# A change to a kernel

A Trainium2 kernel in raw Bass. Each change is traced through the code before it is run; then its result is given, and at the end why.

## The inputs

From the reference program:

~~~python
D_MODEL = 1024
BATCH = 1
SEQ = 256
DEPTH = 2
MEM_LEN = 256
N_EVEN = (DEPTH + 1) // 2
N_ODD = DEPTH // 2
MIX_WIDTH = D_MODEL
A_WIDTH = MIX_WIDTH // 2
A_CONV = 3
B_WIDTH = MIX_WIDTH - A_WIDTH
POOL_WINDOWS = (2, 4, 8, 16)
B_GROUP = B_WIDTH // len(POOL_WINDOWS)
IN_COLS = 3 * A_WIDTH + B_WIDTH
C_CONV = 31
XATTN_HEADS = 4
XATTN_HEAD_DIM = D_MODEL // XATTN_HEADS
D_FF = ((8 * D_MODEL // 3 + 255) // 256) * 256
N_EXPERTS = 8
TOP_K = 2
D_FF_EXPERT = 7 * D_MODEL // 2
EPS = 1e-6
DEPTH_2 = 1
CHUNK = 64
Q_BLOCK = 128
MEM_HEADS = 4
MEM_DIM = D_MODEL // MEM_HEADS
FOX_DIM = 64
FOX_W = D_MODEL // 4
FOX_HEADS = FOX_W // FOX_DIM
DIFF_QK_DIM = 32
DIFF_V_DIM = 2 * DIFF_QK_DIM
DIFF_W = D_MODEL // 4
DIFF_HEADS = DIFF_W // DIFF_V_DIM
HGRN_DIM = 128
HGRN_W = D_MODEL - FOX_W - DIFF_W
HGRN_HEADS = HGRN_W // HGRN_DIM
MIX_W = FOX_W + DIFF_W + HGRN_W
IN_SIZES = (FOX_W, FOX_W, FOX_W, FOX_HEADS, DIFF_W, DIFF_W, DIFF_W, HGRN_W, HGRN_W, HGRN_W, HGRN_W)
def setup_inputs(seed=0):
    out = dict(first_inputs(seed))
    for name, value in second_inputs(seed + 1).items():
        if name != "x":
            out[name + "_2"] = value
    return out
def setup_inputs(seed=0):
    import zlib
    import numpy as np
    out = dict(_drawn_inputs(seed))
    spreads = {}
    factors = {'xa_norm': 5.349,
     'lam_q2_2': 4.048,
     'lam_k2_2': 6.62,
     'diff_norm_g_2': 10.045,
     'hgrn_norm_g_2': 8.0,
     'fox_fb_2': 3.204,
     'lam_q1_2': 5.918,
     'lam_k1_2': 2.672}
    for name, (base, spread) in spreads.items():
        noise = np.random.default_rng([zlib.crc32(name.encode()), seed]).standard_normal(out[name].shape)
        drawn = base * np.exp(spread * noise) if base else spread * noise
        out[name] = jnp.asarray(drawn.astype(out[name].dtype))
    for name, factor in factors.items():
        out[name] = (out[name] * factor).astype(out[name].dtype)
    return out
~~~

## The kernel

This version passes the check below. Parts that the changes do not touch are left out, as marked.

~~~python
from contextlib import ExitStack
import numpy as np
import concourse.bass as bass
from concourse import mybir
F32 = mybir.dt.float32
F32R = mybir.dt.float32r
I32 = mybir.dt.int32
ALU = mybir.AluOpType
ACT = mybir.ActivationFunctionType
X = mybir.AxisListType.X
P = 128
T = 256
HALVES = T // P
D = 1024
KC = D // P
PANEL = 512
HALF = KC * PANEL // 2
SLOTS = 3
SPLITS = 3
# ... lines 20 to 25 left out
TAPS_ON_PE = 2
# ... lines 27 to 79 left out
def _unit(name, weight, c0, n, columns, src, layer=0):
# ... lines 81 to 83 left out
    src = "memory" if tag == "B" else "x"
# ... lines 85 to 121 left out
MOES = {
# ... lines 123 to 145 left out
def program(nc, ins, const_in, out):
    ctx = ExitStack()
    with ctx:
# ... lines 149 to 151 left out
        def S(name):
            if name not in sems:
                sems[name] = ctx.enter_context(nc.semaphore(name))
            return sems[name]
        ring = sb("ring", [P, 7, HALF])
        w_high = sb("w_high", [P, SPLITS, HALF], F32R)
        w_low = sb("w_low", [P, SPLITS, HALF], F32R)
        parts = sb("parts", [P, 3 * KC * P], F32R)
        x_high, x_low = (parts[:, i * D:(i + 1) * D].rearrange("p (k t) -> p k t", t=P) for i in range(2))
        h_high, h_low = (parts[:, 2 * D + i * 512:2 * D + (i + 1) * 512].rearrange("p (k t) -> p k t", t=P) for i in range(2))
        const = sb("const", [P, RESIDENT])
        H = sb("H", [P, HALVES, D])
        XS = sb("XS", [P, HALVES, D])
# ... lines 165 to 172 left out
        ps = ctx.enter_context(nc.psum_tensor("ps", [P, 8, 512], F32))
# ... lines 174 to 178 left out
        def w_(off, *shape):
            n = int(np.prod(shape))
            v = work[:, off:off + n]
            if len(shape) == 2:
                return v.rearrange("p (a b) -> p a b", b=shape[1])
            if len(shape) == 3:
                return v.rearrange("p (a b c) -> p a b c", b=shape[1], c=shape[2])
            return v
# ... lines 187 to 195 left out
        def vec(name, r=0):
            a = VEC_AT[name] + r
            return cols[:, a:a + 1]
# ... lines 199 to 206 left out
        ssq, var, std, rstd, rstd16 = sm(2), sm(2), sm(2), sm(2), sm(2)
# ... lines 208 to 228 left out
        RK = gates[:, 72:106].rearrange("p (a e) -> p a e", e=17)
        CBS = gates[:, 106:118].rearrange("p (a e) -> p a e", e=6)
        GS = gates[:, 118:122]
# ... lines 232 to 253 left out
        FACTOR = {"ffn": (w_(1024, T), w_(1280, 2, P)), "gate": (w_(4352, T), w_(4608, 2, P))}
# ... lines 255 to 295 left out
        landed, landed_count = [], {}
# ... lines 297 to 323 left out
        def wait_panel(eng, i):
            s, v = landed[i]
            eng.wait_ge(S(f"landed{s}"), v)
# ... lines 327 to 348 left out
        def moe_sem(k, name):
            return S(f"moe{k}_{name}")
        @block.sync
        def _(sync):
            def load(i, wait):
# ... lines 354 to 356 left out
                for where, src in pieces:
# ... lines 358 to 362 left out
                    sync.dma_start(dst, src).then_inc(S(f"landed{slot(i)}"), 16)
            def experts(k, source):
                c = MOES[k]
                slots, halves = c["slots"], stream(c)
                sync.sem_inc(moe_sem(k, "split"), slots)
                def group(g, turn):
                    for j, (kind, chunk, half) in enumerate(halves):
                        sync.wait_ge(moe_sem(k, "split"), turn * len(halves) + (j + 1))
                        src = source(kind, g, chunk, half)
                        dst = ring[:, j % slots, :].rearrange("p (k n) -> p k n", n=src.shape[2])
                        sync.dma_start(dst, src).then_inc(moe_sem(k, f"landed{j % slots}"), 16)
# ... lines 374 to 376 left out
                turns = sync.value_load(count[0:1, k - 1:k], min_val=c["groups"], max_val=2 * c["groups"])
# ... lines 378 to 382 left out
                if k == 1:
                    sync.wait_ge(moe_sem(k, "split"), turns * len(halves) + slots)
            last = {0: 0, 1: 10, 2: 14, 3: 36, 4: 46}
            n_dense = moe1_panel
            sync.dma_start(H[:, :, :], ins["x"][0].rearrange("(a p) d -> p a d", p=P)).then_inc(S("x_loaded"), 16)
# ... lines 388 to 412 left out
        def _(pool):
# ... lines 414 to 424 left out
            def memory(turns, name):
                pool.wait_ge(S("turned"), 4 * turns)
                pool.dma_start(XS[:, :, :], ins[name][0].rearrange("(a p) d -> p a d", p=P)).then_inc(S("memory_loaded"), 16)
            loads = {0: 0, 1: 0}
            def row(b, src):
                if loads[b]:
                    pool.wait_ge(S(f"brow{b}_used"), loads[b])
                loads[b] += 1
                pool.dma_start(brow[:, b, :], src).then_inc(S(f"brow{b}_loaded"), 16)
            def expert_rows(k, source, ready, value, dst):
                pool.wait_ge(S(ready), value)
                pool.dma_start(row_store[k].rearrange("(a p) d -> p a d", p=P), source[:, :, :]).then_inc(S("rows_stored"), 16)
                if k == 2:
                    pool.wait_ge(S("xs_ready"), 6)
# ... lines 439 to 443 left out
                turns = pool.value_load(count[0:1, k - 1:k], min_val=MOES[k]["groups"], max_val=2 * MOES[k]["groups"])
                with pool.Fori(0, turns) as it:
                    pool.wait_ge(moe_sem(k, "outputs_by_act"), it + 1)
                    pool.sem_inc(S("rows_asked"), 1)
                    pool.indirect_dma_start(sums[k], bass.IndirectOffsetOnAxis(add_at[:, 0:1], 0), expert_out[:, :], None,
                                            compute_op=ALU.add).then_inc(moe_sem(k, "rows_added"), 16)
                    pool.wait_ge(moe_sem(k, "rows_wanted"), it + 1)
                    pool.sem_inc(S("rows_asked"), 1)
                    pool.indirect_dma_start(expert_in[:, :], None, row_store[k], bass.IndirectOffsetOnAxis(rows_at[:, 0:1], 0))\
                        .then_inc(moe_sem(k, "rows_loaded"), 16)
                pool.wait_ge(moe_sem(k, "rows_added"), turns * 16 + 16)
                pool.sem_inc(S("rows_asked"), 1)
# ... lines 456 to 488 left out
            pool.dma_start(out[0].rearrange("(a p) d -> p a d", p=P), H[:, :, :]).then_inc(S("levels_loaded"), 16)
            pool.wait_ge(S("levels_loaded"), 32)
        @block.tensor
        def _(pe):
# ... lines 493 to 763 left out
            memory_projections("B", "xs_ready", 3)
# ... lines 765 to 789 left out
            def route(k, ready, value, src):
# ... lines 791 to 794 left out
                E, G = MOES[k]["experts"], MOES[k]["groups"]
# ... lines 796 to 816 left out
                mm(ps[:, 5, 16:16 + G], ONES, SEL[:, 1, 0:G], start=False, stop=True).then_inc(S("ranks_ready"), 1)
            def experts(k, x):
# ... lines 819 to 834 stand in the diff
                        last = mm(ps[:, 7, 0:FILLED + 1], PR[:, tc, :], CBS[:, tc, :], start=(tc == 0), stop=(tc == 1))
                    last.then_inc(moe_sem(k, "rows_found"), 1)
                def turn_rows(turn):
# ... lines 838 to 840 left out
                    last.then_inc(moe_sem(k, "gathered"), 1)
                def turn_picks():
                    pe.wait_ge(S("last_picked"), k)
                    for tc in range(2):
                        last = nc.tensor.transpose(ps[:, 7, T + tc * P:T + (tc + 1) * P], PR[:, tc, :], IDENT)
# ... lines 846 to 855 left out
                        .then_inc(S("scattered"), 1)
                pe.sem_inc(moe_sem(k, "read"), SPLITS)
# ... lines 858 to 864 stand in the diff
                        for fb in range(4):
                            last = nc.tensor.transpose(ps[:, 4, fb * P:(fb + 1) * P], HID[:, fb, :], IDENT)
                        last.then_inc(moe_sem(k, "hidden_turned"), 1)
                    for j, (kind, ch, half) in enumerate(halves):
                        pe.wait_ge(moe_sem(k, "split"), it * N + (j + 1 + NS))
                        wh, wl = w_high[:, j % SPLITS, :], w_low[:, j % SPLITS, :]
                        if j == N - 4:
                            turn_rows(it + 1)
                        if j == N - 3:
                            turn_hidden(C - 1)
                        if kind == "down":
                            if half == 0:
                                if ch == 0:
                                    pe.wait_ge(moe_sem(k, "outputs_by_act"), it + 1)
                                pe.wait_ge(moe_sem(k, "hidden_split"), it * C + (ch + 1))
# ... lines 880 to 886 left out
                        else:
                            bank = 0 if kind == "gate" else 1
                            if half == 0:
                                pe.wait_ge(moe_sem(k, "silu" if kind == "gate" else "gated"), it * C + (ch + 1))
                            for f in range(4):
                                kc, o = 4 * half + f, f * PANEL
                                last = product(ps[:, bank, :], (x_high[:, kc, :], x_low[:, kc, :]),
                                               (wh[:, o:o + PANEL], wl[:, o:o + PANEL]),
                                               start=(kc == 0), stop=(kc == KC - 1))
                        last.then_inc(moe_sem(k, "read"), 1)
                        for t in range(C - 1):
                            if j == chunk_at(t) + 5:
# ... lines 899 to 904 stand in the diff
                pe.wait_ge(S("added"), 4 * k)
            route(1, None, None, None)
            experts(1, XS)
            turn(H, "h_ready", 1)
# ... lines 909 to 914 left out
            def fox_scores():
                evicted("fqk")
                for tc in range(2):
                    for place, h in enumerate(HEAD_ORDER):
# ... lines 919 to 925 left out
                        else:
                            o = ps[:, 5 + place // 2, place % 2 * T:place % 2 * T + T]
                            mm(o, q, FQK[p0:p0 + 64, 2 + h // 2, :], start=True, stop=False)
# ... lines 929 to 935 stand in the diff
                        p0, keys = 64 * (h % 2) + 32 * which, (tc + 1) * P
                        n, bank = (P, 4 + 3 * (place // 2)) if tc == 0 else (T, 5 + place // 2)
# ... lines 938 to 944 stand in the diff
                for place in range(4):
# ... lines 946 to 998 left out
            project("fqk", first=True)
# ... lines 1000 to 1006 stand in the diff
            turn_map(1)
            project("dqk", halves=(1,))
            attend_map(1, FV)
            turn_keys()
# ... lines 1011 to 1017 stand in the diff
            diff_scores(1)
# ... lines 1019 to 1027 left out
            attend_map(2, DV)
            evicted("hf")
# ... lines 1030 to 1036 stand in the diff
                if lv + 2 < 8:
                    level_spans(lv + 2)
# ... lines 1039 to 1049 left out
            turn(XS, "xs_ready", 5)
# ... lines 1051 to 1053 left out
            attention("C", 2, H, "h_ready", 2)
            route(2, "h_ready", 3, H)
            experts(2, H)
        @block.scalar
        def _(act):
            A = nc.scalar.activation
            n_ = {"sq": 0, "sqrt": 0, "turn": 0, "high": 0, "ln": 0}
# ... lines 1061 to 1073 left out
            def layer_norm(src=H):
# ... lines 1075 to 1082 left out
            def rms(src, ready, n, junk=XS, shared=True):
                squares(src, ready, n, junk, shared)
                root()
            def columns(dst, gain, banks=(4, 5)):
                n_["turn"] += 1
                act.wait_ge(S("turned"), 4 * n_["turn"] - 2)
                for kc in range(4):
                    src = ps[:, 4 + kc // 2, kc % 2 * T:kc % 2 * T + T]
                    if gain is None:
                        last = A(dst[:, kc, :], src, ACT.Copy)
                    else:
                        last = A(dst[:, kc, :], src, ACT.Copy, scale=vec(gain[0], gain[1] + kc))
                    if kc % 2:
                        last.then_inc(S("columns_by_act"), 1)
            def columns_high(gain, half=None):
                if half != 1:
                    n_["turn"] += 1
                for kc in range(KC) if half is None else range(4 * half, 4 * half + 4):
# ... lines 1101 to 1103 left out
                    if gain is None:
                        last = A(XT_high[:, kc, :], src, ACT.Copy)
# ... lines 1106 to 1109 left out
            def highs(end):
                while n_["high"] < end:
                    q = n_["high"]
                    wait_panel(act, pieces_split[q][0])
                    if q >= SPLITS:
                        act.wait_ge(S("parts_read"), q - SPLITS + 1)
                    A(half_tile(q, w_high), half_source(q), ACT.Copy).then_inc(S("parts_high"), 1)
# ... lines 1117 to 1121 left out
            def take_columns(name, dst):
                u = UNIT[name]
                unit_ready(act, u)
                A(dst, PAIRS[u % 2].rearrange("p a (b t) -> p (a b) t", t=T), ACT.Copy).then_inc(S(f"unit_read{u % 2}"), 1)
# ... lines 1126 to 1133 left out
            def map_columns(n):
                act.wait_ge(S("probs_turned"), n)
                A(MAPS_T[n][0], ps[:, 4:6, :].rearrange("p a (b t) -> p (a b) t", t=T), ACT.Copy).then_inc(S("probsT_by_act"), 1)
# ... lines 1137 to 1157 left out
            def attention(tag, a, gain, ready):
                def softmax_pair(p):
                    for tc in range(2):
                        act.wait_ge(S("pair_bias"), 4 * a + 2 * p + tc + 1)
                        for g in range(2):
                            j = 4 * tc + 2 * p + g
                            last = A(PROB[:, tc, 2 * p + g, :], ps[:, 4 + 2 * p + tc, g * T:g * T + T], ACT.Exp, bias=nbias[:, j:j + 1],
                                     scale=(1.0 / 16 if tag == "C" else rstd16[:, tc:tc + 1]), accum_out=den[:, j:j + 1])
# ... lines 1166 to 1200 left out
            A(cols[:, 0:VEC_ROWS], ps[:, 0, 0:VEC_ROWS], ACT.Copy).then_inc(S("cols_ready"), 1)
# ... lines 1202 to 1211 left out
            for g in range(4):
                last = A(w_(10240, KC, T)[:, 4 + g, :], ps[:, 4 + g // 2, g % 2 * T:g % 2 * T + T], ACT.Copy,
                         scale=vec("ev_pool_scale", g))
# ... lines 1215 to 1220 left out
            rms(H, "h_updated", 2)
            act.wait_ge(S("small_loaded"), 16 * 10)
            A(router_parts[1][:, :, 0:8], router1, ACT.Copy)
            A(router_parts[2][:, :, 0:16], router, ACT.Copy).then_inc(S("router_by_act"), 1)
# ... lines 1225 to 1241 left out
            rms(H, "ffn_added", 2, junk=w_(6144, HALVES, D))
            highs(halves_to("value0"))
            for j in range(2):
# ... lines 1245 to 1247 left out
                for b in range(4):
                    last = A(w_(2304, 4, T)[:, b, :], w_(3328, 4, T)[:, b, :], ACT.Sigmoid, bias=vec("od_pw1_b", 8 + 4 * j + b))
# ... lines 1250 to 1255 left out
            for b in range(TAPS_ON_PE):
                for k in range(CONV):
# ... lines 1258 to 1260 left out
                    A(w_(5376, DIAGONALS, P)[:, i % DIAGONALS, :], IDENT, ACT.Copy,
                      scale=vec("od_dw_w", KC * k + KC - TAPS_ON_PE + b)).then_inc(S("diagonal_ready"), 1)
            act.wait_ge(S("diagonal_used"), TAPS_ON_PE * CONV)
            for b in range(TAPS_ON_PE):
                kc = KC - TAPS_ON_PE + b
                last = A(w_(2304, KC, T)[:, kc, :], ps[:, 4 + b, 0:T], ACT.Identity, bias=vec("od_dw_b", kc))
# ... lines 1267 to 1269 left out
            for kc in range(KC):
                A(w_(0, KC, T)[:, kc, :], w_(2304, KC, T)[:, kc, :], ACT.Silu, scale=vec("od_ln_g", kc), bias=vec("od_ln_b", kc))
                last = A(XT_high[:, kc, :], w_(2304, KC, T)[:, kc, :], ACT.Silu, scale=vec("od_ln_g", kc), bias=vec("od_ln_b", kc))
                if kc % 2:
# ... lines 1274 to 1287 stand in the diff
                def outputs(turn):
                    act.wait_ge(moe_sem(k, "read"), turn * N + SPLITS)
                    act.wait_ge(moe_sem(k, "rows_added"), turn * 16 + 16)
                    A(expert_out.rearrange("p (a n) -> p a n", a=2), ps[:, 2:4, :], ACT.Copy).then_inc(moe_sem(k, "outputs_by_act"), 1)
# ... lines 1292 to 1301 stand in the diff
                    def hidden_high(ch):
                        act.wait_ge(moe_sem(k, "hidden_turned"), it * C + (ch + 1))
                        A(h_parts[ch % 2][0], ps[:, 4, :].rearrange("p (k t) -> p k t", t=P), ACT.Copy)\
                            .then_inc(moe_sem(k, "hidden_high"), 1)
                    for j in range(N):
                        if j == EMPTY_AT:
                            outputs(it)
                        for ch in range(C):
                            if j == chunk_at(ch) + 4:
                                silu(ch)
                            if j == chunk_at(ch) + 8:
                                hidden_high(ch)
# ... lines 1314 to 1322 stand in the diff
                E = MOES[k]["experts"]
                A(LOGIT_ROWS[0:2 * E, :], ps[0:2 * E, 4, 0:T], ACT.Copy).then_inc(S("logit_rows"), 1)
            columns_high(("od_norm_moe", 0), 0)
            columns_high(("od_norm_moe", 0), 1)
            squares(H, "h_updated", 4, XS, True)
            logit_rows(1)
# ... lines 1329 to 1334 stand in the diff
            layer_norm()
            highs(halves_to("fqk", 1))
# ... lines 1337 to 1343 left out
            A(FQK[:, 0:2, :], PAIRS[u % 2][:, 0, :].rearrange("p (b t) -> p b t", t=T), ACT.Copy, scale=0.125)
            A(FQK[:, 2:4, :], PAIRS[u % 2][:, 1, :].rearrange("p (b t) -> p b t", t=T), ACT.Copy).then_inc(S(f"unit_read{u % 2}"), 1)
# ... lines 1346 to 1348 left out
            step(A(ffa, ffa, ACT.Exp, scale=-1.0))
# ... lines 1350 to 1356 left out
            step(A(LF, LF, ACT.Exp, scale=-1.0))
            A(LF, LF, ACT.Ln, bias=1.0).then_inc(S("log1p_ready"), 1)
            A(KR, PAIRS[u % 2], ACT.Sigmoid, scale=-1.0).then_inc(S("recurrent_keys"), 1)
# ... lines 1360 to 1364 left out
            A(KH, ps[:, 4:6, :].rearrange("p a (b t) -> p (a b) t", t=T), ACT.Copy).then_inc(S("keys_columns"), 1)
# ... lines 1366 to 1396 left out
            layer_norm()
            columns_high(None)
# ... lines 1399 to 1404 stand in the diff
        def _(dve):
            V = nc.vector
            step = Steps(dve, S("vector_step"))
            n_ = {"sq": 0, "rt": 0, "xs": 0, "turn": 0, "act": 0, "halves": 0, "ln": 0, "b0": 0, "b1": 0}
            MUL, ADD, SUB = ALU.mult, ALU.add, ALU.subtract
            def rsqrt(dst=None, src=None):
                n_["rt"] += 1
                dve.wait_ge(S("deviation_ready"), n_["rt"])
                step(V.reciprocal(dst if dst is not None else rstd, src if src is not None else std))
            def factor(junk=XS):
                n_["sq"] += 1
                step(V.tensor_tensor_reduce(out=junk[:, 1, :], in0=H[:, 1, :], in1=H[:, 1, :], scale=1.0, scalar=0.0,
# ... lines 1417 to 1419 left out
            def factor_rows(name):
                row, rows = FACTOR[name]
                for tc in range(2):
                    last = V.tensor_scalar(rows[:, tc, :], ONES, rstd[:, tc:tc + 1], None, MUL)
# ... lines 1424 to 1427 left out
            def rms(src, dst, eps, gain=None):
                n_["sq"] += 1
                if src is H:
                    step(V.tensor_tensor_reduce(out=dst[:, 1, :], in0=src[:, 1, :], in1=src[:, 1, :], scale=1.0, scalar=0.0,
# ... lines 1432 to 1435 left out
                g = None if gain is None else row(gain)
                for tc in range(2):
                    if gain is None:
                        last = V.tensor_scalar(dst[:, tc, :], src[:, tc, :], rstd[:, tc:tc + 1], None, MUL)
                    else:
                        last = V.scalar_tensor_tensor(dst[:, tc, :], src[:, tc, :], rstd[:, tc:tc + 1], g, MUL, MUL)
                if gain is not None:
                    use_row(gain, last)
                    dve.sem_inc(S("xs_ready"), 1)
                else:
                    last.then_inc(S("xs_ready"), 1)
            def columns(dst, gain):
# ... lines 1448 to 1450 left out
                for kc in range(4, 8):
# ... lines 1452 to 1454 left out
                    else:
                        last = V.tensor_scalar(dst[:, kc, :], src, vec(gain[0], gain[1] + kc), None, MUL)
                    if kc % 2:
                        last.then_inc(S("columns_by_vector"), 1)
            def columns_low(gain, half=None):
                if half != 1:
                    n_["turn"] += 1
                for kc in range(KC) if half is None else range(4 * half, 4 * half + 4):
# ... lines 1463 to 1465 left out
                    src, high = ps[:, 4 + kc // 2, kc % 2 * T:kc % 2 * T + T], XT_high[:, kc, :].bitcast(F32)
                    if gain is None:
                        last = V.tensor_tensor(XT_low[:, kc, :], src, high, SUB)
                    else:
                        last = V.scalar_tensor_tensor(XT_low[:, kc, :], src, vec(gain[0], gain[1] + kc), high, MUL, SUB)
# ... lines 1471 to 1500 left out
            def use_row(b, last):
                last.then_inc(S(f"brow{b}_used"), 1)
                dve.wait_ge(S(f"brow{b}_used"), n_[f"b{b}"])
            def row(b):
                n_[f"b{b}"] += 1
                dve.wait_ge(S(f"brow{b}_loaded"), 16 * n_[f"b{b}"])
                return brow[:, b, :]
            def layer_norm(signal, src=H):
# ... lines 1509 to 1524 left out
                dve.sem_inc(S(signal), 1)
# ... lines 1526 to 1542 left out
            def map_scores(tc):
# ... lines 1544 to 1546 left out
            def attention(tag, a, gain):
# ... lines 1548 to 1568 left out
                def attended_low(h):
                    dve.wait_ge(S("attended_high"), 4 * a + h + 1)
                    V.tensor_tensor(XT_low[:, 2 * h:2 * h + 2, :], ps[:, 4 + h, :].rearrange("p (b t) -> p b t", t=T),
                                    XT_high[:, 2 * h:2 * h + 2, :].bitcast(F32), SUB).then_inc(S("attended_low"), 1)
# ... lines 1573 to 1651 left out
            dve.sem_inc(S("pooled"), 1)
# ... lines 1653 to 1660 left out
            dve.sem_inc(S("h_updated"), 1)
            attention("A", 0, ("xa_norm", 0))
            dve.sem_inc(S("h_updated"), 1)
# ... lines 1664 to 1681 left out
            def ffn_hidden(f):
# ... lines 1683 to 1688 left out
                V.tensor_tensor(f_parts(FL), F, f_parts(FH).bitcast(F32), SUB).then_inc(S("ffn_hidden_split"), 1)
# ... lines 1690 to 1721 left out
            for j in range(2):
# ... lines 1723 to 1730 left out
                dve.sem_inc(S("gate_scaled"), 1)
# ... lines 1732 to 1739 left out
                for b in range(4):
                    last = V.scalar_tensor_tensor(inner[:, b, :], inner[:, b, :], vec("od_pw1_b", 4 * j + b),
# ... lines 1742 to 1744 left out
                if j == 0:
                    rms(XS, XS, EPS)
                    lows(halves_to("value1"))
            columns(XT, ("xa_norm_mem", 8))
            for k in range(CONV):
                for kc in range(KC - TAPS_ON_PE):
                    wv = vec("od_dw_w", KC * k + kc)
                    if k == 0:
                        last = V.tensor_scalar(CO[:, kc, :], HC[:, kc, 0:T], wv, vec("od_dw_b", kc), MUL, ADD)
# ... lines 1754 to 1756 left out
            dve.sem_inc(S("features_by_vector"), 1)
# ... lines 1758 to 1761 left out
            step(V.tensor_tensor(CO, CO, rep(MEAN), SUB))
# ... lines 1763 to 1767 left out
            for kc in range(KC):
# ... lines 1769 to 1771 left out
                last = V.tensor_tensor(XT_low[:, kc, :], SQ[:, kc, :], XT_high[:, kc, :].bitcast(F32), SUB)
# ... lines 1773 to 1775 left out
            b = row(0)
            use_row(0, V.tensor_tensor(H[:, :, :], H[:, :, :], b.rearrange("p (a n) -> p a n", a=1).broadcast_to([P, 2, D]), ADD))
# ... lines 1778 to 1783 left out
            dve.sem_inc(S("h_updated"), 1)
            attention("B", 1, ("xa_norm", 8))
            dve.sem_inc(S("h_updated"), 1)
            def first_best(values, a, n, best, pick, tmp):
# ... lines 1788 to 1790 left out
                step(V.tensor_tensor(tmp, values, v3(best), ALU.is_equal))
                step(V.tensor_tensor(tmp, tmp, iom, MUL))
                step(V.tensor_reduce(VI[:, 0:a], tmp, X, ALU.min))
                step(V.tensor_tensor(pick, iom, v3(VI[:, 0:a]), ALU.is_equal))
            def remove(values, pick):
                step(V.scalar_tensor_tensor(values, pick, -REMOVED, values, MUL, ADD))
            def ranks(k):
                c = MOES[k]
                G, M = c["groups"], c["members"]
                dve.wait_ge(S("ranks_ready"), k)
                r = ps[:, 5, 0:16].rearrange("p (a e) -> p a e", e=8)[:, :, 0:G]
                step(V.scalar_tensor_tensor(RK[:, :, 0:G], r, 1.0, SEL[:, :, 0:G], ADD, MUL))
                step(V.tensor_scalar(RK[:, :, 0:G], RK[:, :, 0:G], -1.0, None, ADD))
                V.tensor_scalar(RK[:, :, G:2 * G], RK[:, :, 0:G], -float(P), None, ADD)
                V.memset(RK[:, :, 2 * G:2 * G + 1], -1.0)
                V.memset(CB[:, :, 2 * G * M:(2 * G + 1) * M], 0.0)
                V.tensor_copy(CB[:, :, G * M:2 * G * M], CB[:, :, 0:G * M])
# ... lines 1808 to 1813 stand in the diff
                N, NS = len(halves), c["slots"]
                PR, HID, SG = w_(0, 2, P), w_(1536, PANEL), w_(2048, PANEL)
                iota = c_("iota")
                def pick(turn):
                    for tc in range(2):
                        V.tensor_copy(CBS[:, tc, 0:M], CB[:, tc, bass.ds(turn * M, M)])
                        last = V.tensor_scalar(PR[:, tc, :], iota, RK[:, tc, bass.ds(turn, 1)], None, ALU.is_equal)
                    last.then_inc(moe_sem(k, "picked"), 1)
                def pick_last(turn):
# ... lines 1823 to 1830 stand in the diff
                def places():
                    V.tensor_scalar(next_at[:, :], ps[:, 7, FILLED:FILLED + 1], UNFILLED, SPARE, ADD, ALU.min)
# ... lines 1833 to 1844 left out
                def outputs_low():
                    dve.wait_ge(S("last_outputs"), k)
                    V.tensor_tensor(y_low.rearrange("p (a n) -> p a n", a=2), ps[:, 2:4, :],
                                    y_high.bitcast(F32).rearrange("p (a n) -> p a n", a=2), SUB)\
                        .then_inc(S("outputs_by_vector"), 1)
                def add(i):
                    dve.wait_ge(S("scattered"), 4 * (k - 1) + (i + 1))
                    d = dst[:, i // 2, i % 2 * 512:(i % 2 + 1) * 512]
# ... lines 1853 to 1864 stand in the diff
                        m = ch // c["chunks"]
                        V.scalar_tensor_tensor(HID, ps[:, 1, :], GS[:, m:m + 1], SG, MUL, MUL).then_inc(moe_sem(k, "gated"), 1)
                    def hidden_low(ch):
                        dve.wait_ge(moe_sem(k, "hidden_high"), it * C + (ch + 1))
                        V.tensor_tensor(h_parts[ch % 2][1], ps[:, 4, :].rearrange("p (k t) -> p k t", t=P),
                                        h_parts[ch % 2][0].bitcast(F32), SUB).then_inc(moe_sem(k, "hidden_split"), 1)
                    for j in range(N):
                        if j == PICK_AT:
                            pick(it + 1)
                        if j == MOVE_AT:
                            move_places(it)
                        if j == ROWS_AT + 3:
                            rows_wanted(it + 1)
# ... lines 1878 to 1880 left out
                            if j == chunk_at(ch) + 8:
                                hidden_low(ch)
# ... lines 1883 to 1891 stand in the diff
                dve.wait_ge(S("rows_back"), 16 * k)
                for i in range(4):
                    add(i)
                dve.wait_ge(S("added"), 4 * k)
            columns_low(("od_norm_moe", 0), 1)
            factor()
            dve.wait_ge(S("const_loaded"), 16)
            step(V.tensor_scalar(IOM, c_("iota")[:, 0:16], -99.0, None, ADD))
# ... lines 1900 to 1912 left out
            step(V.tensor_tensor(SEL, e8(O0), e8(O1), ADD))
            dve.sem_inc(S("chosen"), 1)
# ... lines 1915 to 1925 stand in the diff
            r3 = lambda t, n: t.rearrange("p (a n) -> p a n", n=1).broadcast_to([P, 2, n])
# ... lines 1927 to 1930 left out
            experts(1, H)
            dve.sem_inc(S("moe_done"), 1)
# ... lines 1933 to 1936 left out
            g = row(1)
            for tc in range(2):
                last = V.scalar_tensor_tensor(H[:, tc, :], H[:, tc, :], rstd[:, tc:tc + 1], g, MUL, MUL)
            use_row(1, last)
# ... lines 1941 to 1949 left out
            step(V.tensor_tensor(nlam, lame[:, 1:2], lame[:, 0:1], SUB))
# ... lines 1951 to 1961 left out
            step(V.tensor_tensor(logf_fox, logf_fox, ffa, SUB))
            V.tensor_scalar(minus_logf, logf_fox, -1.0, None, MUL).then_inc(S("fox_log"), 1)
# ... lines 1964 to 1974 stand in the diff
                step(last)
# ... lines 1976 to 1983 left out
            V.scalar_tensor_tensor(LF, PAIRS[u % 2], 0.0, LF, ALU.min, SUB).then_inc(S(f"unit_read{u % 2}"), 1)
            lows(halves_to("dv"))
            dve.wait_ge(S("small_attended"), 1)
            V.tensor_copy(XS[:, :, 0:256], ps[:, 7, :].rearrange("p (a n) -> p a n", a=2)).then_inc(S("small_read"), 1)
# ... lines 1988 to 1991 left out
            lows(halves_to("hq"))
# ... lines 1993 to 1999 stand in the diff
                                                      mask, MUL, ADD)
                return last
            step(masked_map(0))
            dve.sem_inc(S("diff_map"), 1)
# ... lines 2004 to 2006 left out
            use_row(0, masked_map(1))
            dve.sem_inc(S("diff_map"), 1)
# ... lines 2009 to 2041 left out
            lows(halves_to("hg"))
# ... lines 2043 to 2049 stand in the diff
                V.tensor_scalar(dss, dss, 1.0 / d, LN_EPS, MUL, ADD).then_inc(S("variance_ready"), 1)
            def head_scale(src, d, gain, extra):
# ... lines 2052 to 2061 left out
            for lv in range(8):
# ... lines 2063 to 2065 left out
                if lv == 3:
                    head_variance(h4(OD), h4(XS[:, :, 512:768]), 64)
# ... lines 2068 to 2076 left out
            V.tensor_tensor(OH, OH, HG, MUL).then_inc(S("xs_ready"), 1)
            dve.wait_ge(S("xs_ready"), 5)
# ... lines 2079 to 2092 left out
            V.tensor_scalar(XS[:, :, :], H[:, :, :], ALPHA, None, MUL).then_inc(S("xs_ready"), 1)
# ... lines 2094 to 2104 left out
            dve.sem_inc(S("chosen"), 1)
# ... lines 2106 to 2120 left out
            dve.sem_inc(S("moe_done"), 1)
# ... lines 2122 to 2141 left out
~~~

## The check

Each version is built for the chip and then run in the instruction-level simulator with its race detector on. The run must end, and the outputs must be finite and agree with the reference within bounds. A version can fail by a data race, a semaphore race, a deadlock, NaN or inf, wrong values, a read of memory that it has not written, or a refusal by the build. The simulator fills memory that was never written with NaN and refuses most reads of bytes that still belong to an earlier tile.

## Change 1, to the kernel above

~~~diff
--- before.py
+++ after.py
@@ -819,16 +819,17 @@
                 c = MOES[k]
                 M, NS, C, halves = c["members"], c["slots"], c["members"] * c["chunks"], stream(c)
                 N = len(halves)
-                PR, HID = w_(0, 2, P), w_(1536, 4, P)
+                PR, PR_SCALED, HID = w_(0, 2, P), w_(256, 2, P), w_(1536, 4, P)
                 def gather(turn):
                     pe.wait_ge(moe_sem(k, "picked"), turn + 1)
                     for tc in range(2):
                         mm(ps[:, 7, 0:FILLED + 1], PR[:, tc, :], CBS[:, tc, :], start=(tc == 0), stop=(tc == 1))
                     for kc in range(KC):
                         for tc in range(2):
-                            last = mm(ps[:, 5 + kc // 4, kc % 4 * P:kc % 4 * P + P], x[:, tc, kc * P:(kc + 1) * P],
-                                      PR[:, tc, :], start=(tc == 0), stop=(tc == 1))
-                    last.then_inc(moe_sem(k, "gathered"), 1)
+                            last = mm(ps[:, kc // 2, kc % 2 * P:kc % 2 * P + P], H[:, tc, kc * P:(kc + 1) * P],
+                                      (PR_SCALED if k == 1 else PR)[:, tc, :], start=(tc == 0), stop=(tc == 1))
+                        if kc % 2:
+                            last.then_inc(S("first_gathered"), 1)
                 def find_rows(turn):
                     pe.wait_ge(moe_sem(k, "picked"), turn + 1)
                     for tc in range(2):
@@ -858,7 +859,7 @@
                 gather(0)
                 pe.wait_ge(S("turns_ready"), k)
                 turns = pe.value_load(count[0:1, k - 1:k], min_val=c["groups"], max_val=2 * c["groups"])
-                with pe.Fori(0, turns) as it:
+                def a_turn(it):
                     pe.wait_ge(moe_sem(k, "gathered_split"), it + 1)
                     def turn_hidden(ch):
                         pe.wait_ge(moe_sem(k, "gated"), it * C + (ch + 2))
@@ -899,6 +900,9 @@
                                 turn_hidden(t)
                         if j == ROWS_AT:
                             find_rows(it + 1)
+                a_turn(0)
+                with pe.Fori(1, turns) as it:
+                    a_turn(it)
                 turn_picks()
                 for i in range(4):
                     scatter(i)
@@ -929,7 +933,7 @@
                             mm(o[:, 0:P], first, upto, start=False, stop=False)
                             mm(o[:, P:T], first, ones, start=False, stop=False)
                             last = mm(o[:, P:T], second, upto, start=False, stop=True)
-                    last.then_inc(S("fox_scores"), 1)
+                    last.then_inc(S("map_scores"), 1)
             def diff_scores(which):
                 for tc in range(2):
                     for place, h in enumerate(HEAD_ORDER):
@@ -938,7 +942,7 @@
                         o = ps[:, bank, place % 2 * n:place % 2 * n + n]
                         last = mm(o, DQK[p0:p0 + 32, h // 2, tc * P:(tc + 1) * P], DQK[p0:p0 + 32, 2 + h // 2, 0:keys],
                                   start=True, stop=True)
-                    last.then_inc(S("diff_scores"), 1)
+                    last.then_inc(S("map_scores"), 1)
             def turn_map(n):
                 first, second = MAPS[n]
                 pe.wait_ge(S("probs_ready"), 2 * n)
@@ -1000,7 +1004,7 @@
             project("fv")
             project("hf", halves=(0,))
             fox_sums()
-            pe.wait_ge(S("fox_sums_read"), 1)
+            pe.wait_ge(S("small_read"), 1)
             fox_scores()
             project("hf", halves=(1,))
             project("dqk", halves=(0,))
@@ -1011,7 +1015,7 @@
             project("dv")
             evicted("dqk")
             pe.wait_ge(S("keys_columns"), 1)
-            pe.wait_ge(S("small_read"), 1)
+            pe.wait_ge(S("small_read"), 2)
             diff_scores(0)
             project("hq", halves=(0,))
             pe.wait_ge(S("diff_map"), 1)
@@ -1030,7 +1034,7 @@
             pe.wait_ge(S("levels_loaded"), 16)
             level_spans(0)
             project("hg", halves=(1,))
-            pe.wait_ge(S("small_read"), 2)
+            pe.wait_ge(S("small_read"), 3)
             level_spans(1)
             evicted("hi")
             for lv in range(8):
@@ -1274,14 +1278,28 @@
                     last.then_inc(S("columns_by_act"), 1)
             highs(halves_to("pw2_1"))
             attention("B", 1, ("xa_norm", 8), ("h_updated", 3))
+            def first_high(k, j):
+                act.wait_ge(moe_sem(k, f"landed{j}"), 16)
+                act.wait_ge(moe_sem(k, "read"), j + 1)
+                A(w_high[:, j, :], ring[:, j, :], ACT.Copy).then_inc(moe_sem(k, "high"), 1)
             def experts(k):
                 c = MOES[k]
                 NS, C, halves = c["slots"], c["members"] * c["chunks"], stream(c)
                 N = len(halves)
                 SG = w_(2048, PANEL)
                 uses = {q: sum(1 for j in range(N) if j % NS == q) for q in range(NS)}
+                def first_gathered_high():
+                    for p in range(4):
+                        act.wait_ge(S("first_gathered"), 4 * (k - 1) + p + 1)
+                        src = ps[:, p, 0:2 * P].rearrange("p (k t) -> p k t", t=P)
+                        if k == 1:
+                            for i in range(2):
+                                last = A(x_high[:, 2 * p + i, :], src[:, i, :], ACT.Copy, scale=vec("od_norm_moe", 2 * p + i))
+                        else:
+                            last = A(x_high[:, 2 * p:2 * p + 2, :], src, ACT.Copy)
+                        last.then_inc(S("first_gathered_high"), 1)
                 def gathered_high(turn):
-                    act.wait_ge(moe_sem(k, "gathered"), turn + 1)
+                    act.wait_ge(moe_sem(k, "gathered"), turn)
                     for b in range(2):
                         last = A(x_high[:, 4 * b:4 * b + 4, :], ps[:, 5 + b, :].rearrange("p (k t) -> p k t", t=P), ACT.Copy)
                     last.then_inc(moe_sem(k, "gathered_high"), 1)
@@ -1292,10 +1310,10 @@
                 def last_outputs_high():
                     act.wait_ge(moe_sem(k, "read"), turns * N + SPLITS)
                     A(y_high.rearrange("p (a n) -> p a n", a=2), ps[:, 2:4, :], ACT.Copy).then_inc(S("last_outputs"), 1)
-                gathered_high(0)
+                first_gathered_high()
                 act.wait_ge(S("turns_ready"), k)
                 turns = act.value_load(count[0:1, k - 1:k], min_val=c["groups"], max_val=2 * c["groups"])
-                with act.Fori(0, turns) as it:
+                def a_turn(it):
                     def silu(ch):
                         act.wait_ge(moe_sem(k, "read"), it * N + (chunk_at(ch) + 2 + SPLITS))
                         A(SG, ps[:, 0, :], ACT.Silu).then_inc(moe_sem(k, "silu"), 1)
@@ -1314,9 +1332,14 @@
                         if j == N - 1:
                             gathered_high(it + 1)
                             hidden_high(C - 1)
+                        if isinstance(it, int) and j < SPLITS:
+                            continue
                         act.wait_ge(moe_sem(k, f"landed{j % NS}"), it * (16 * uses[j % NS]) + 16 * (j // NS + 1))
                         act.wait_ge(moe_sem(k, "read"), it * N + (j + 1))
                         A(w_high[:, j % SPLITS, :], ring[:, j % NS, :], ACT.Copy).then_inc(moe_sem(k, "high"), 1)
+                a_turn(0)
+                with act.Fori(1, turns) as it:
+                    a_turn(it)
                 last_outputs_high()
             def logit_rows(k):
                 act.wait_ge(S("logits_ready"), 2 * k - 1)
@@ -1329,6 +1352,8 @@
             root()
             act.wait_ge(S("exp_wanted"), 1)
             A(PAIRW[:, 1, :], PAIRW[:, 0, :], ACT.Exp).then_inc(S("exp_ready"), 1)
+            for j in range(SPLITS):
+                first_high(1, j)
             experts(1)
             rms(H, "moe_done", 1, shared=False)
             highs(halves_to("fqk", -1))
@@ -1399,6 +1424,8 @@
             logit_rows(2)
             act.wait_ge(S("logits_ready"), 4)
             A(LG, ps[:, 5, 32:64].rearrange("p (a e) -> p a e", e=16), ACT.Sigmoid).then_inc(S("router_by_act"), 1)
+            for j in range(SPLITS):
+                first_high(2, j)
             experts(2)
             layer_norm(XS)
         @block.vector
@@ -1808,6 +1835,9 @@
                 step(V.tensor_reduce(CMAX, ps[:, 5, 16:16 + G], X, ALU.max))
                 step(V.tensor_scalar(CMAX, CMAX, float(P), float(G), ALU.is_gt, MUL))
                 V.tensor_scalar(count[:, k - 1:k], CMAX, float(G), None, ADD).then_inc(S("turns_ready"), 1)
+            def first_low(k, j):
+                dve.wait_ge(moe_sem(k, "high"), j + 1)
+                V.tensor_tensor(w_low[:, j, :], ring[:, j, :], w_high[:, j, :].bitcast(F32), SUB).then_inc(moe_sem(k, "split"), 1)
             def experts(k, dst):
                 c = MOES[k]
                 M, C, halves = c["members"], c["members"] * c["chunks"], stream(c)
@@ -1823,8 +1853,19 @@
                     for tc in range(2):
                         last = V.tensor_scalar(PR[:, tc, :], iota, RK[:, tc, bass.ds(turn, 1)], None, ALU.is_equal)
                     last.then_inc(S("last_picked"), 1)
+                def first_gathered_low():
+                    for p in range(4):
+                        dve.wait_ge(S("first_gathered_high"), 4 * (k - 1) + p + 1)
+                        src = ps[:, p, 0:2 * P].rearrange("p (k t) -> p k t", t=P)
+                        for i in range(2):
+                            kc = 2 * p + i
+                            if k == 1:
+                                V.scalar_tensor_tensor(x_low[:, kc, :], src[:, i, :], vec("od_norm_moe", kc), x_high[:, kc, :].bitcast(F32), MUL, SUB)
+                            else:
+                                V.tensor_tensor(x_low[:, kc, :], src[:, i, :], x_high[:, kc, :].bitcast(F32), SUB)
+                    V.tensor_copy(GS[:, 0:M], ps[:, 7, 0:M]).then_inc(moe_sem(k, "gathered_split"), 1)
                 def gathered_low(turn):
-                    dve.wait_ge(moe_sem(k, "gathered_high"), turn + 1)
+                    dve.wait_ge(moe_sem(k, "gathered_high"), turn)
                     V.tensor_tensor(x_low[:, :, :], ps[:, 5:7, :].rearrange("p b (k t) -> p (b k) t", t=P),
                                     x_high[:, :, :].bitcast(F32), SUB)
                     V.tensor_copy(GS[:, 0:M], ps[:, 7, 0:M]).then_inc(moe_sem(k, "gathered_split"), 1)
@@ -1853,12 +1894,24 @@
                     V.tensor_tensor(d, d, ps[:, 5 + i % 2, :], ADD).then_inc(S("added"), 1)
                 dve.sem_inc(moe_sem(k, "silu"), 1)
                 dve.sem_inc(moe_sem(k, "gated"), 1)
+                if k == 1:
+                    for tc in range(2):
+                        V.tensor_scalar(w_(256, 2, P)[:, tc, :], iota, RK[:, tc, 0:1], rstd[:, tc:tc + 1], ALU.is_equal, MUL)
                 pick(0)
-                gathered_low(0)
+                for j in range(2):
+                    first_low(k, j)
+                first_gathered_low()
+                first_low(k, 2)
                 places()
+                if k == 1:
+                    g = row(0)
+                    for tc in range(2):
+                        last = V.scalar_tensor_tensor(XS[:, tc, :], H[:, tc, :], rstd[:, tc:tc + 1], g, MUL, MUL)
+                    use_row(0, last)
+                    dve.sem_inc(S("xs_ready"), 1)
                 dve.wait_ge(S("turns_ready"), k)
                 turns = dve.value_load(count[0:1, k - 1:k], min_val=c["groups"], max_val=2 * c["groups"])
-                with dve.Fori(0, turns) as it:
+                def a_turn(it):
                     def hidden_rows(ch):
                         dve.wait_ge(moe_sem(k, "read"), it * N + (chunk_at(ch) + 4 + SPLITS))
                         dve.wait_ge(moe_sem(k, "silu"), it * C + (ch + 2))
@@ -1883,9 +1936,14 @@
                         if j == N - 1:
                             hidden_low(C - 1)
                             gathered_low(it + 1)
+                        if isinstance(it, int) and j < SPLITS:
+                            continue
                         dve.wait_ge(moe_sem(k, "high"), it * N + (j + 1))
                         V.tensor_tensor(w_low[:, j % SPLITS, :], ring[:, j % NS, :], w_high[:, j % SPLITS, :].bitcast(F32), SUB)\
                             .then_inc(moe_sem(k, "split"), 1)
+                a_turn(0)
+                with dve.Fori(1, turns) as it:
+                    a_turn(it)
                 pick_last(turns - 1)
                 picks_ready()
                 outputs_low()
@@ -1915,11 +1973,6 @@
             step(V.tensor_tensor(PAIRW[:, 0, :], V1[:, 0:2], V0[:, 0:2], SUB))
             rsqrt()
             V.tensor_tensor(PAIRW[:, 0, :], PAIRW[:, 0, :], rstd, MUL).then_inc(S("exp_wanted"), 1)
-            g = row(0)
-            for tc in range(2):
-                last = V.scalar_tensor_tensor(XS[:, tc, :], H[:, tc, :], rstd[:, tc:tc + 1], g, MUL, MUL)
-            use_row(0, last)
-            dve.sem_inc(S("xs_ready"), 1)
             dve.wait_ge(S("exp_ready"), 1)
             step(V.tensor_scalar(PAIRW[:, 2, :], PAIRW[:, 1, :], 1.0, None, ADD))
             step(V.reciprocal(PAIRW[:, 2, :], PAIRW[:, 2, :]))
@@ -1964,11 +2017,11 @@
             lows(halves_to("dqk", -1))
             cs = ffa
             dve.wait_ge(S("fox_sums"), 1)
-            V.tensor_copy(cs, ps[:, 7, 496:504].rearrange("p (a e) -> p a e", e=4)).then_inc(S("fox_sums_read"), 1)
-            dve.wait_ge(S("fox_sums_read"), 1)
+            V.tensor_copy(cs, ps[:, 7, 496:504].rearrange("p (a e) -> p a e", e=4)).then_inc(S("small_read"), 1)
+            dve.wait_ge(S("small_read"), 1)
             masks = row(0).rearrange("p (k a t) -> p k a t", k=2, a=2)
             for tc in range(2):
-                dve.wait_ge(S("fox_scores"), tc + 1)
+                dve.wait_ge(S("map_scores"), tc + 1)
                 for place, h in enumerate(HEAD_ORDER):
                     last = V.scalar_tensor_tensor(MAPS[1][tc][:, place, :], map_scores(tc)[:, place // 2, place % 2, :], cs[:, tc, h:h + 1],
                                                   masks[:, 0, tc, 0:(tc + 1) * P], ADD, ADD)
@@ -1993,7 +2046,7 @@
             def masked_map(which):
                 n = 2 + which
                 for tc in range(2):
-                    dve.wait_ge(S("diff_scores"), 2 * which + tc + 1)
+                    dve.wait_ge(S("map_scores"), 2 * which + tc + 3)
                     mask = masks[:, 1, tc:tc + 1, 0:(tc + 1) * P].broadcast_to([P, 2, (tc + 1) * P])
                     for a in range(2):
                         last = V.scalar_tensor_tensor(MAPS[n][tc][:, 2 * a:2 * a + 2, :], map_scores(tc)[:, a, :, :], 32.0 ** -0.5,
@@ -2043,7 +2096,7 @@
             dve.wait_ge(S("small_attended"), 2)
             OD, OH = XS[:, :, 256:512], XS[:, :, 512:1024]
             V.tensor_copy(OD, ps[:, 7, :].rearrange("p (a n) -> p a n", a=2)).then_inc(S("small_read"), 1)
-            dve.wait_ge(S("small_read"), 2)
+            dve.wait_ge(S("small_read"), 3)
             def head_variance(src, scratch, d):
                 step(V.tensor_tensor(scratch, src, src, MUL))
                 step(V.tensor_reduce(dss, scratch, X, ADD))
~~~

### Trace

1. The diff in order.
- PE `experts`: adds `PR_SCALED = w_(256, 2, P)`. `gather` writes banks 0 to 3 at 256 columns each, reads `H`, and signals `first_gathered` four times.
- PE loop: `a_turn(0)` is peeled and `Fori(1, turns)` follows.
- `fox_scores` and `diff_scores` become `map_scores`. `fox_sums_read` becomes `small_read`, whose later values rise by one.
- ACT: `first_high` fills three slots of `w_high`; `first_gathered_high` is new; `gathered_high` waits one less; turn 0 is peeled and skips j < 3.
- DVE: `first_low`, `first_gathered_low` and the `PR_SCALED` write are new. The `XS` normalisation moves behind the first gather, and turn 0 is peeled.

2. Is the first gather the right value for k=1? The old path gathered `XS = H * rstd * g`. The new selector is `tensor_scalar(w_(256,2,P)[:, tc, :], iota, RK[:, tc, 0:1], rstd[:, tc:tc+1], is_equal, MUL)`, so each one becomes that row's rstd. The matmul gives columns with the feature on the partition, and `vec("od_norm_moe", kc)` supplies the gain per partition. `x_high` is the rounded scaled value and `x_low` is `src * gain - x_high`. For k=2, `H` with plain `PR` is what `experts(2, H)` already passed. Chunks kc = 0,1 go to bank 0 and kc = 6,7 to bank 3, columns 0:256, and both readers use `2 * p + i`. The values agree.

3. Who writes `PR_SCALED` before PE reads it? DVE writes work columns 256 to 511, then `pick(0)` signals `picked`. DVE is strict FIFO, and the signal sits on a later DVE instruction. `RK` column 0 comes from a `step`, and `rstd` from `step` in `rsqrt`. `HID` begins at 1536 and `PR` ends at 256. Other holders of 256 to 511 are mostly in left-out lines. Both scalars are [P,1]; the operand form is legal.

4. Could the gather clear a bank whose group is still open? Bank p receives kc even, tc 0 and 1, closed, then kc odd. Per the Trainium skill's PSUM page, `first_mm` clears bits and not data, so the finished even half survives. Reads of bank p start after `first_gathered` 4(k-1)+p+1, carried by the odd chunk's last matmul. PE has then moved to bank p+1. DVE reads bank p after `first_gathered_high`, while ACT goes to p+1. No bank is shared in this pipeline.

5. Can PE overwrite banks 0 and 1 too soon? `a_turn(0)` waits `gathered_split` 1, on the `GS` copy after all eight `x_low` writes. ACT's reads precede those through `first_gathered_high`. The earlier dense readers of banks 0 to 3 precede `picked`: DVE by its own order, ACT through `exp_ready` for k=1 and `router_by_act` for k=2.

6. Counts of `gathered`: no increment now comes from the first gather. `turn_rows(1)` makes it 1 and `gathered_high(1)` waits 1; a middle turn it=2 calls `gathered_high(3)` and waits 3; the last waits `turns`. `gathered_low(turn)` waits `gathered_high` at `turn`, also one less. `gathered_split` gets 1 from the first form, then one per turn, so PE's `it + 1` holds.

7. Counts of the weight halves. ACT makes `high` 1, 2, 3 through `first_high`, and the peeled turn continues at j=3 with `high` 4. DVE does `first_low` 0, 1, then 2, and continues at j=3 waiting 4. `split` starts at NS from sync, so PE's 1 + NS for j=0 is met. At it=1 the wait is N + 1, after exactly N increments. Inside `Fori`, `it` is a loop value and not a Python int, so nothing is skipped.

8. Is `w_high` free early? `first_high` waits `read` at j+1, raised by `pe.sem_inc(..., SPLITS)` before `gather(0)`. The skill's PSUM page says a sequencer increment does not prove matmul completion. However, ACT also waits for `logits_ready` (`logit_rows(1)`, or 4 for k=2), raised by later PE work than the dense panels, and MATMULs complete in order. DVE's `w_low` write follows `ranks_ready`.

9. Does early splitting close a cycle? ACT sends `exp_ready` or `router_by_act` before `first_high`. PE reaches `read` after `route`, which needs `chosen`; for k=1 DVE raises it before `exp_wanted`. DVE runs `pick(0)` before `first_low`. Sync issues the first three loads from its own initial `split` credit. The chain is acyclic.

10. The moved `XS` write: `xs_ready` keeps its ordinal. `squares(..., XS, True)` and `factor()` used XS as junk before `rsqrt` returned, so the write is still behind them. `brow0_used` is only later, and no printed DVE wait between the old and new places needs pool. The first gather no longer reads XS. Later rows come from `row_store` after pool's wait.

11. Does ACT's `outputs(0)` meet DVE's read of banks 2 and 3? It reads `ps[:, 2:4, :]` at `EMPTY_AT` after `read` SPLITS and `rows_added` 16. `read` 3 is already met by the initial increment. If `EMPTY_AT` exceeds 3, ACT's j=3 wait for `read` 4 demands PE's first product, hence `gathered_split`, and the reads are ordered. If it is 3 or less, only `rows_added` stands between. For k=1 that first 16 may lie behind `xs_ready`; for k=2 `xs_ready` 6 precedes the first gather. `EMPTY_AT` and the initial `rows_added` are in left-out lines, so this stays an open exposure. The content is harmless: the dummy output previously also held old bank data.

12. The `small_read` merge: DVE increments for `cs`, XS and OD give 1, 2, 3; PE waits 1, 2, 3, and DVE waits 1 and 3. `map_scores`: fox gives 1, 2; diff 0 gives 3, 4; diff 1 gives 5, 6. The waits `2*which+tc+3` give 3, 4, 5, 6. Each semaphore has one incrementing engine, so no wait has two sources.

13. Bank 7: `GS` and `places()` read columns written before the first gather group. The next `find_rows(1)` waits `picked` 2, which DVE raises after `places()`.

14. Weighing: every printed count and value closes. The riskiest new access is the gather into banks 0 to 3, closed against PE by `pe.wait_ge(moe_sem(k, "gathered_split"), it + 1)`. The remaining doubt is ACT's `outputs(0)` beside DVE on banks 2 and 3, which would be a bank conflict only for a small `EMPTY_AT`. The forecast is a pass, with that as the main reservation.

Verdict before the run: it passes the check (chance of passing: 69 in 100).

### Result

The version failed with a data race.

~~~text
PsumBankConflict: PSUM bank conflict (core 0): Activation READ(ps) and the earlier DVE READ(ps) both use PSUM bank 2, partitions 0-31, and nothing orders them: the earlier instruction is DVE instruction #1406 and engine Activation is only synchronized with DVE instructions through #1398.
Prior Instruction I-12980 : DVE TensorTensor out=[dt.float32r@parts_set+1664:[[3072, 128], [1, 128]]] in=[dt.float32@ps_set+1152:[[4096, 128], [1, 128]], dt.float32@parts_set+640:[[3072, 128], [1, 128]]] op=AluOpType.subtract 
Current Instruction I-10707 : ACT Activation wait:S[moe2_rows_added]>=16 out=[dt.float32@work_set+5120:[[12288, 128], [1, 1024]]] in=[dt.float32@ps_set+1024:[[4096, 128], [1, 1024]], 0, 1, 0] func=ActivationFunctionType.Copy  update:S[moe2_outputs_by_act]++1
  F
~~~

## Trying a fix

Step 11 found this. `I-10707` is `outputs(0)` for `k=2`, past `S[moe2_rows_added]>=16`, reading banks 2 and 3; `I-12980`, DVE `#1406`, reads bank 2 (1152, `kc=5`), but Activation is synchronized only through `#1398`. It needs `gathered_split`. The message is cut after `F`.

~~~diff
--- before.py
+++ after.py
@@ -1305,4 +1305,5 @@
                     last.then_inc(moe_sem(k, "gathered_high"), 1)
                 def outputs(turn):
+                    act.wait_ge(moe_sem(k, "gathered_split"), turn + 1)
                     act.wait_ge(moe_sem(k, "read"), turn * N + SPLITS)
                     act.wait_ge(moe_sem(k, "rows_added"), turn * 16 + 16)
~~~

The `GS` copy raises `gathered_split` after every DVE read in `first_gathered_low`, so `outputs(0)` follows them for both values of `k`. DVE needs only `high` 1 and 2 and `first_gathered_high`, all sent earlier by ACT. Later turns wait for `gathered_low(it)`, whose ACT inputs belong to the previous turn, so no cycle appears. DVE alone raises the semaphore. The remaining risk is a hidden fault later in `moe2` or in left-out lines. Chance of passing: 85 in 100.

The patched version passed the check.

The run confirms that the wait on `gathered_split` removes the race, within a patched version that was not run on a chip. It cures the fault; from turn 1 on, `outputs` also waits for `gathered_low(it)`, which reads banks 5 and 6, not 2 and 3. That gives up no part of the change. A wait for `gathered_split` 1 in the peeled turn alone, before `outputs(0)`, would cover the same reads.

## Why change 1 failed

The deciding rule is the message's and also the Trainium skill's PSUM page: a ScalarE read and a VectorE read of one bank and quadrant collide, with error 1004 and mostly wrong data. Before the change the gather used banks 5 and 6, so `outputs` met no such reader. A chip would be harmed when the two reads overlap in time (not run).

The trace in hindsight. Step 11 found the exact pair, then left it as "an open exposure", and step 14 forecast a pass. The value of `EMPTY_AT` is not printed, but the reported race fits only a small one. In the loop, reaching slot j already requires `read` at it·N + j, so `act.wait_ge(moe_sem(k, "read"), turn * N + SPLITS)` in `outputs` would add nothing for `EMPTY_AT` of 3 or more. The peeled turn also skips those waits for j < 3.

The initial `rows_added` 16 could be inferred as well: pool adds rows only after `outputs_by_act` it + 1, and finally waits for turns·16 + 16.

Step 11's "The content is harmless" weighed only ACT's output. DVE's colliding read feeds `x_low`, which is live. Step 4's "No bank is shared in this pipeline" stopped at p=3 and did not follow ACT onward to its next access of banks 2 and 3.

To carry over. When a change moves a matmul result into other PSUM banks, follow each engine past its last read of them to its next access there, and find a wait that covers the other engine's reads. A wait that a start credit already meets orders only what came before that credit.
